# A change to a kernel

A Trainium2 kernel in raw Bass. Each change is traced through the code before it is run; then its result is given, and at the end why.

## The inputs

From the reference program:

~~~python
D_MODEL = 1024
BATCH = 1
SEQ = 256
DEPTH = 1
N_MEM = 256
EPS = 1e-6
FOX_HEADS = 8
FOX_HEAD_DIM = 64
FOX_WIDTH = FOX_HEADS * FOX_HEAD_DIM
Q_BLOCK = 128
GDN_HEADS = 4
GDN_HEAD_DIM = 128
GDN_WIDTH = GDN_HEADS * GDN_HEAD_DIM
CONV_WIDTH = 4
CHUNK = 64
MIX_WIDTH = FOX_WIDTH + GDN_WIDTH
IN_PROJ_SIZES = (FOX_WIDTH, FOX_WIDTH, FOX_WIDTH, FOX_HEADS,
                 GDN_WIDTH, GDN_WIDTH, GDN_WIDTH, GDN_WIDTH, GDN_HEADS, GDN_HEADS)
IN_PROJ_WIDTH = sum(IN_PROJ_SIZES)
SPLIT_POINTS = tuple(np.cumsum(IN_PROJ_SIZES)[:-1].tolist())
MEM_HEADS = 4
MEM_HEAD_DIM = D_MODEL // MEM_HEADS
D_FF = 2816
FFN_RESIDUAL_WEIGHT = 0.5
CONV_WIDTH_2 = D_MODEL
CONV_TAPS = 31
DIFF_HEADS = 8
DIFF_HEAD_DIM = 64
DIFF_V_DIM = 2 * DIFF_HEAD_DIM
QK_WIDTH = DIFF_HEADS * 2 * DIFF_HEAD_DIM
ATTN_WIDTH = DIFF_HEADS * DIFF_V_DIM
ROPE_THETA = 500000.0
ROPE_DIM = DIFF_HEAD_DIM // 4
IN_SIZES = (CONV_WIDTH_2, CONV_WIDTH_2, QK_WIDTH, QK_WIDTH, ATTN_WIDTH, D_MODEL, D_MODEL)
def setup_inputs(seed=0):
    out = dict(first_inputs(seed))
    for name, value in second_inputs(seed + 1).items():
        if name != "x":
            out[name + "_2"] = value
    return out
def setup_inputs(seed=0):
    import zlib
    import numpy as np
    out = dict(_drawn_inputs(seed))
    spreads = {}
    factors = {'ffn1_post_norm': 3.338,
     'gdn_out_norm': 3.304,
     'mix_post_norm': 2.901,
     'mem_pre_norm': 3.858,
     'mem_kv_norm': 2.733,
     'mem_post_norm': 3.343,
     'ffn2_pre_norm': 4.346,
     'ffn2_post_norm': 6.842,
     'norm1_g_2': 6.874,
     'conv_dw_b_2': 64.0,
     'conv_ln_g_2': 43.695,
     'conv_ln_b_2': 64.0,
     'b_pw2_2': 64.0,
     'q_norm_g_2': 8.0,
     'k_norm_g_2': 8.0,
     'lambda_q1_2': 64.0,
     'lambda_k1_2': 64.0,
     'lambda_q2_2': 8.0,
     'lambda_k2_2': 8.0,
     'subln_g_2': 39.775,
     'norm2_g_2': 6.784,
     'router_bias_2': 8.0}
    for name, (base, spread) in spreads.items():
        noise = np.random.default_rng([zlib.crc32(name.encode()), seed]).standard_normal(out[name].shape)
        drawn = base * np.exp(spread * noise) if base else spread * noise
        out[name] = __import__('jax').numpy.asarray(drawn.astype(out[name].dtype))
    for name, factor in factors.items():
        out[name] = (out[name] * factor).astype(out[name].dtype)
    return out
~~~

## The kernel

This version passes the check below. Parts that the changes do not touch are left out, as marked.

~~~python
from contextlib import ExitStack
import math
import numpy as np
import concourse.bass as bass
from concourse import mybir
F32 = mybir.dt.float32
F32R = mybir.dt.float32r
I32 = mybir.dt.int32
ALU = mybir.AluOpType
ACT = mybir.ActivationFunctionType
AX = mybir.AxisListType
P = 128
D = 1024
DC = D // P
S = 256
# ... lines 16 to 31 left out
        self.eng, self.own, self.count = eng, own, {}
    def __call__(self, ins, sem=None):
# ... lines 34 to 37 left out
class Queue:
    def __init__(self, eng, full, free):
        self.eng, self.full, self.free, self.n = eng, full, free, 0
    def fill(self):
        if self.n >= 8:
            self.eng.wait_ge(self.free, self.n - 7)
        self.n += 1
        return (self.n - 1) % 8
    def take(self):
        self.n += 1
        self.eng.wait_ge(self.full, self.n)
        return (self.n - 1) % 8
# ... lines 50 to 65 left out
def program(nc, A, out, ctx):
# ... lines 67 to 71 left out
    def sb(name, shape, dt=F32):
        return ctx.enter_context(nc.sbuf_tensor(name, shape, dt))
    ring = [sb(f"ring{i}", [P, SLOT]) for i in range(NS)]
    wide = [r[:, 0:DC * 512].rearrange("p (c n) -> p c n", c=DC) for r in ring]
    down = [r[:, DC * 512:SLOT].rearrange("p (f n) -> p f n", f=2) for r in ring]
    h = sb("h", [P, T, D])
    xn = sb("xn", [P, T, D])
    xT = sb("xT", [P, DC, S])
    ident = sb("ident", [P, P])
    tri1 = sb("tri1", [P, 2 * P])
    tri, ones = tri1[:, 0:P], tri1[:, P:2 * P]
    tri_chunk = sb("tri_chunk", [P, P])
    ones_chunk = sb("ones_chunk", [P, P])
    causal = sb("causal", [P, P])
    causal_chunk = sb("causal_chunk", [P, P])
    levels = sb("levels", [P, LEVELS, P])
    earlier = sb("earlier", [P, 8, 8])
    eps = sb("eps", [P, 1])
    stat = sb("stat", [P, 32])
    sm = sb("sm", [P, 528])
    gainb = [sb(f"gainb{i}", [P, D]) for i in range(2)]
    preg = sb("preg", [P, 5, DC])
    arena = sb("arena", [P, ARENA])
    ps = [ctx.enter_context(nc.psum_tensor(f"bank{i}", [P, 512], F32)) for i in range(8)]
# ... lines 96 to 104 left out
    def carve(start, *shape):
        end = start + int(np.prod(shape))
        assert end <= ARENA, (start, shape)
        return view(arena, start, shape), end
    def every(ap, *shape):
        for _ in shape:
            ap = ap.unsqueeze(1)
        return ap.to_broadcast([ap.shape[0], *shape, ap.shape[-1]])
    def along(ap, n):
        ap = ap.unsqueeze(len(ap.shape))
        return ap.to_broadcast([*ap.shape[:-1], n])
    psum_full, psum_free = sem("psum_full"), sem("psum_free")
# ... lines 117 to 127 left out
    class Pe:
        def __init__(self, eng):
            self.eng, self.q = eng, Queue(eng, psum_full, psum_free)
# ... lines 131 to 136 left out
        def get(self):
            self.sets += 1
            self.eng.wait_ge(operands_set, self.sets)
        def released(self):
            release.append((psum_full, self.q.n))
    class Vec:
        def __init__(self, eng):
            self.eng, self.do = eng, Steps(eng, v_step)
            self.q = Queue(eng, psum_full, psum_free)
            self.outs = self.gains = 0
        def feed(self):
            self.eng.sem_inc(operands_set, 1)
# ... lines 149 to 169 left out
        def get(self):
            self.ins += 1
            self.eng.wait_ge(scalar_in, self.ins)
# ... lines 173 to 201 left out
    def vec_residual(v, banks, weight):
# ... lines 203 to 207 left out
        for t in range(T):
            for n in range(2):
                at = slice(n * 512, (n + 1) * 512)
# ... lines 211 to 215 left out
    def vec_to_features(v, dst, chunks, gain=None, tell=True):
        for c in range(0, chunks, 2):
            b = v.q.take()
            if gain is None:
                v.do(v.eng.tensor_copy(dst[:, c:c + 2, :], view(ps[b], 0, (2, S))), psum_free)
            else:
                for k in range(2):
                    v.do(v.eng.tensor_scalar(dst[:, c + k, :], ps[b][:, k * S:(k + 1) * S],
                                             gain[:, c + k:c + k + 1], None, ALU.mult),
                         psum_free if k else None)
        if tell:
            v.feed()
    def pe_to_features(pe, src, chunks):
        for c in range(0, chunks, 2):
            b = pe.q.fill()
# ... lines 231 to 234 left out
            ins.then_inc(psum_full, 1)
# ... lines 236 to 238 left out
    def pe_tokens(pe, lhs, n=512, bias=None):
        w = wide[pe.slot()]
        for t in range(T):
            b = pe.q.fill()
# ... lines 243 to 247 left out
            ins.then_inc(psum_full, 1)
        pe.released()
    def pe_features(pe, rhs):
        w = wide[pe.slot()]
        for f in range(0, 4, 2):
            b = pe.q.fill()
# ... lines 254 to 258 left out
            ins.then_inc(psum_full, 1)
        pe.released()
# ... lines 261 to 276 left out
    class Sp:
        def __init__(self, eng):
            self.eng, self.block = eng, 0
        def load(self, parts):
# ... lines 281 to 284 left out
            pairs = parts(b % NS)
            assert len(pairs) == LOADS
            for dst, src in pairs:
                self.eng.dma_start(dst, src).then_inc(loaded[b % NS], 16)
# ... lines 289 to 295 left out
    addr = {t: nc.lookup_mloc(x).addr for t, x in (("arena", arena), ("xn", xn), ("xT", xT))}
# ... lines 297 to 307 left out
    x_low = parts_at("x_low", "xT", 0, DC, S)
# ... lines 309 to 318 left out
    def vec_cut_x(v):
        v.do(v.eng.tensor_copy(x_high[:], xT[:]))
        v.do(v.eng.tensor_tensor(x_low[:], xT[:], x_high[:].bitcast(F32), ALU.subtract))
        v.feed()
# ... lines 323 to 430 left out
    def dense(tag, gain_at):
# ... lines 432 to 437 left out
        def vec_part(v):
            vec_norm(v, h)
            v.feed()
            vec_to_features(v, xT, DC, preg[:, gain_at], False)
# ... lines 442 to 448 left out
        def sp_part(sp):
# ... lines 450 to 452 left out
            for i in range(NF):
                at = slice(i * FB, (i + 1) * FB)
# ... lines 455 to 476 left out
    def mixer():
# ... lines 478 to 522 left out
        cw_rows = sb("gdn_tap_rows", [12, 4, P])
        ogain = sb("gdn_gain", [P, GD])
# ... lines 525 to 531 left out
        def pe_part(pe):
# ... lines 533 to 537 left out
            b = pe.q.fill()
            for t in range(T):
                for c in range(DC):
                    ins = mm(ps[b][:, t * 16:(t + 1) * 16], xT[:, c, t * P:(t + 1) * P],
                             w[:, c, 0:16], start=c == 0, stop=c == DC - 1)
            ins.then_inc(psum_full, 1)
            pe.released()
            b = pe.q.fill()
            for i in range(4):
                ins = tr(ps[b][:, 12 * i:12 * i + 12], cw_rows[:, i, :], ident[0:12, 0:12])
            ins.then_inc(psum_full, 1)
            for _ in range(5):
                pe_features(pe, xT)
            for _ in range(2):
                pe_tokens(pe, xT)
            pe.get()
            b = pe.q.fill()
# ... lines 555 to 562 left out
            ins.then_inc(psum_full, 1)
            for hd in range(0, FH, 2):
                b = pe.q.fill()
                for k in range(2):
                    one = fg[:, 0, hd + k:hd + k + 1].to_broadcast([P, P])
                    two = fg[:, 1, hd + k:hd + k + 1].to_broadcast([P, P])
# ... lines 569 to 571 left out
                ins.then_inc(psum_full, 1)
            for t in range(T):
                kw = (t + 1) * P
                for heads in bank_heads(t, FH):
                    b = pe.q.fill()
                    for k, hd in enumerate(heads):
                        r = slice(FD * (hd % 2), FD * (hd % 2 + 1))
# ... lines 579 to 581 left out
                    ins.then_inc(psum_full, 1)
            pe.get()
            for t in range(T):
                for c in range(0, 12, 4):
                    b = pe.q.fill()
# ... lines 587 to 589 left out
                    ins.then_inc(psum_full, 1)
            for t in range(T):
                pe.get()
                blocks = [(hd, k) for hd in range(FH) for k in range(t + 1)]
                for i in range(0, len(blocks), 4):
                    b = pe.q.fill()
# ... lines 596 to 598 left out
                    ins.then_inc(psum_full, 1)
            pe.get()
            for t in range(T):
                b = pe.q.fill()
# ... lines 603 to 607 left out
                ins.then_inc(psum_full, 1)
            for t in range(T):
                b = pe.q.fill()
                for hd in range(GH):
                    ins = mm(ps[b][:, hd * P:(hd + 1) * P],
                             fg[:, t, 8 + hd:9 + hd].to_broadcast([P, P]), tri_chunk[:],
                             start=True, stop=True)
                ins.then_inc(psum_full, 1)
            pe.get()
            for src in (qkv[:, :, 0:4, :], qkv[:, :, 4:8, :], kb, qd):
                for t in range(T):
                    b = pe.q.fill()
                    for hd in range(GH):
                        ins = tr(ps[b][:, hd * P:(hd + 1) * P], src[:, t, hd, :], ident[:])
                    ins.then_inc(psum_full, 1)
            pe.get()
            for rhs in (kbT, qT):
                for t in range(T):
                    b = pe.q.fill()
                    for hd in range(GH):
                        at = slice(t * P, (t + 1) * P)
                        ins = mm(ps[b][:, hd * P:(hd + 1) * P], kT[:, hd, at], rhs[:, hd, at],
                                 start=True, stop=True)
                    ins.then_inc(psum_full, 1)
            def four(lhs, rhs):
                for t in range(T):
                    b = pe.q.fill()
# ... lines 635 to 637 left out
                    ins.then_inc(psum_full, 1)
# ... lines 639 to 648 left out
            for n in range(S // CH):
                t, r0 = n // 2, CH * (n % 2)
                r = slice(r0, r0 + CH)
                at = slice(t * P + r0, t * P + r0 + CH)
                if n:
                    pe.get()
                    b = pe.q.fill()
# ... lines 656 to 658 left out
                    ins.then_inc(psum_full, 1)
                pe.get()
                b = pe.q.fill()
# ... lines 662 to 667 left out
                ins.then_inc(psum_full, 1)
                if n < S // CH - 1:
                    b = pe.q.fill()
# ... lines 671 to 673 left out
                    ins.then_inc(psum_full, 1)
# ... lines 675 to 678 left out
            pe_product(pe, xT)
        def vec_part(v):
# ... lines 681 to 685 left out
            v.feed()
            vec_to_features(v, xT, DC, preg[:, 1])
# ... lines 688 to 720 left out
            for dst in (fv, gz):
                for t in range(T):
                    b = v.q.take()
                    do(cp(dst[:, t, :], ps[b][:]), psum_free)
# ... lines 725 to 733 left out
            v.feed()
# ... lines 735 to 759 left out
            v.feed()
# ... lines 761 to 765 left out
            for t in range(T):
                v.answer()
                v.feed()
# ... lines 769 to 772 left out
            v.feed()
# ... lines 774 to 803 left out
            v.feed()
            for dst in (qT, kT, kbT, qdT):
                for t in range(T):
                    b = v.q.take()
                    do(cp(dst[:, :, t * P:(t + 1) * P], view(ps[b], 0, (GH, P))), psum_free)
            v.feed()
            for dst in (LT, dec):
                for t in range(T):
                    b = v.q.take()
                    do(tt(dst[:, t], view(ps[b], 0, (GH, P)), dec[:, t], ALU.mult), psum_free)
# ... lines 814 to 821 left out
            for k in range(LEVELS):
                for t in range(T):
                    do(tt(Mb[:, t], LT[:, t], every(levels[:, k, :], GH), ALU.mult))
                v.feed()
                four(lambda t, b: cp(T1[:, t], b))
                v.feed()
# ... lines 828 to 833 left out
            v.feed()
            four(lambda t, b: cp(u[:, t], b))
            four(lambda t, b: cp(wT[:, t], b))
            for n in range(S // CH):
                t, r0 = n // 2, CH * (n % 2)
                r = slice(r0, r0 + CH)
                if n:
                    v.feed()
                    b = v.q.take()
                    do(tt(u[r, t], u[r, t], view(ps[b], 0, (GH, P))[r], ALU.subtract), psum_free)
                v.feed()
# ... lines 845 to 863 left out
            v.feed()
            vec_to_features(v, xT, DC)
# ... lines 866 to 917 left out
    def memory():
# ... lines 919 to 931 left out
        def pe_transposes(pe):
# ... lines 933 to 935 left out
            pe.released()
# ... lines 937 to 943 left out
        def act_squares(a):
            rows, normed = mem_rows()
            a.get()
            for t in range(T):
                a.do(a.eng.activation(normed[:, t], rows[:, t], ACT.Square,
# ... lines 949 to 952 left out
        def act_scale(a):
            rows, normed = mem_rows()
            a.get()
            for t in range(T):
                a.do(a.eng.activation(normed[:, t], rows[:, t], ACT.Copy,
# ... lines 958 to 965 left out
        def pe_part(pe):
# ... lines 967 to 975 left out
            for _ in range(2):
                pe_features(pe, xT)
            pe.get()
            for t in range(T):
                for hd in range(0, MH, 2):
                    b = pe.q.fill()
# ... lines 982 to 986 left out
                    ins.then_inc(psum_full, 1)
            for t in range(T):
                pe.get()
                for hd in range(0, MH, 2):
                    b = pe.q.fill()
# ... lines 992 to 996 left out
                    ins.then_inc(psum_full, 1)
            pe.get()
            for c in range(0, DC, 2):
                b = pe.q.fill()
# ... lines 1001 to 1005 left out
                ins.then_inc(psum_full, 1)
            pe.get()
            pe_product(pe, oT)
        def vec_part(v):
            e, do = v.eng, v.do
            vec_norm(v, h)
            v.feed()
            def take(dst, n):
                for c in range(0, DC, 2):
                    b = v.q.take()
                    do(e.tensor_copy(dst[:, c:c + 2, :], view(ps[b], 0, (2, S))), psum_free)
# ... lines 1017 to 1021 left out
            vec_to_features(v, xT, DC, preg[:, 2])
            take(qT, 4)
            v.feed()
# ... lines 1025 to 1033 left out
            for t in range(T):
# ... lines 1035 to 1037 left out
                v.feed()
            for t in range(T):
                for hd in range(0, MH, 2):
                    b = v.q.take()
                    do(e.tensor_copy(
                        softT[:, hd:hd + 2, :, t * P:(t + 1) * P].rearrange(
                            "p h m q -> p (h m) q"), view(ps[b], 0, (4, P))), psum_free)
            v.feed()
            take(oT, 4)
            v.feed()
            vec_product_residual(v, 1.0)
        def act_part(a):
            act_norm(a, h)
            a.get()
            for t in range(T):
                for hd in range(MH):
                    a.do(a.eng.activation(soft[:, t, hd, :], soft[:, t, hd, :], ACT.Exp,
                                          bias=mx[:, t, hd:hd + 1],
                                          accum_out=den[:, t, hd:hd + 1]))
                a.put()
            act_product_norm(a)
        def sp_part(sp):
            for lo in (0, 512):
                sp.project("mem_w_kv", lo)
            for lo in (1024, 1536):
                sp.project("mem_w_kv", lo)
            for lo in (0, 512):
                sp.project("mem_w_q", lo)
            for lo in (0, 512):
                sp.project("mem_w_o", lo, natural=True)
        ahead = dict(pe_transposes=pe_transposes, vec_squares=vec_squares, vec_scale=vec_scale,
                     act_squares=act_squares, act_scale=act_scale, sp_rows=sp_rows,
                     vec_transposed=vec_transposed)
        return (pe_part, vec_part, act_part, sp_part), ahead
# ... lines 1072 to 1110 stand in the diff
            v.do(v.eng.tensor_tensor(xn[:, t], xn[:, t], shift, ALU.add))
        v.feed()
    def vec_gated_product(v, banks, gate):
        for t in range(T):
            for n in range(2):
                at = slice(n * 512, (n + 1) * 512)
                v.do(v.eng.tensor_tensor(xn[:, t, at], banks(t, n)[:], gate[:, at], ALU.mult))
        v.do(v.eng.tensor_tensor(h[:], h[:], xn[:], ALU.add))
    def hybrid():
        TAPS, MAPS, HD, HEADS = 31, 16, 64, 8
        LAMBDA0 = 0.8 - 0.6 * math.exp(0.0)
        u, e = carve(0, DC, TAPS - 1 + S)
        acc, e = carve(e, DC, S)
        qk0 = e
        qk, e = carve(e, 2 * T, MAPS, HD)
        val, e = carve(e, T, D)
        qk_T0 = e
        qT, e = carve(e, HEADS, S)
        kT, e = carve(e, HEADS, S)
        assert e <= BIAS0
        sq = view(arena, qk_T0, (2 * T, MAPS, HD))
        rot_a, rot_b = (view(arena, qk_T0 + i * 512, (2 * T, MAPS, 8)) for i in range(2))
        tap_rows = arena[0:TAPS + 3, qk0 + 2048:qk0 + 2048 + D]
        soft, e = carve(0, MAPS * 3 * P)
        tiles = [soft[:, 0:MAPS * P].rearrange("p (m k) -> p m k", m=MAPS),
                 soft[:, MAPS * P:].rearrange("p (m k) -> p m k", m=MAPS)]
        softT, e = carve(e, 2 * HEADS, P)
        y_attn = qT.rearrange("p c s -> p (c s)").rearrange("p (t n) -> p t n", t=T)
        gate_conv = kT.rearrange("p c s -> p (c s)").rearrange("p (t n) -> p t n", t=T)
        gate_attn = val
        gate_stage, e = carve(0, T, D)
        gate1, e = carve(e, D)
# ... lines 1143 to 1149 left out
        ang, trig, turns = f32s(128, 2, T, 8), f32s(160, 2, T, 8), f32s(192, 2, T, 8)
        pos, lam, mean = f32s(224, T), f32s(226, 4), f32s(230, T)
        var, oss = f32s(232, T), f32s(236, T, HEADS)
        params_E = sb("hybrid_params", [P, 8 * HD + 8])
        pv = lambda lo, n: params_E[:, lo:lo + n]
        dw_b, ln_g, ln_b = (taps[:, :, TAPS + i] for i in range(3))
        qg, kg, lams, sub_g = pv(0, 64), pv(64, 64), pv(128, 256), pv(384, 128)
        inv_freq = pv(512, 8)
        pos_i = sb("positions", [P, T], I32)
        params.extend([(qg, A["q_norm_g_2"][0].partition_broadcast(P)),
                       (kg, A["k_norm_g_2"][0].partition_broadcast(P)),
                       (sub_g, A["subln_g_2"][0].partition_broadcast(P)),
                       (pos_i[:], A["positions_2"][0].rearrange("(t p) -> p t", p=P))])
        params.extend((lams[:, i * HD:(i + 1) * HD], A[n][0].partition_broadcast(P))
                      for i, n in enumerate(("lambda_q1_2", "lambda_k1_2", "lambda_q2_2",
                                             "lambda_k2_2")))
        taps_loaded = sem("tap_rows_loaded")
        conv_step = sem("conv_step")
        THETA, ROT = 500000.0, 16
        def pool_part(eng, g, gains_before):
            if gains_before:
                eng.wait_ge(gain_used, gains_before)
            g(eng.memset(bias_rows, 0.0))
            eng.dma_start(bias_rows[0:6], A["b_ada_2"].rearrange("l (j n) -> (l j) n", j=6))\
               .then_inc(bias_loaded, 16)
            eng.dma_start(bias_rows[6:7], A["b_pw2_2"]).then_inc(bias_loaded, 16)
            eng.dma_start(tap_rows[0:TAPS], A["conv_dw_2"][0]).then_inc(taps_loaded, 16)
            for i, name in enumerate(("conv_dw_b_2", "conv_ln_g_2", "conv_ln_b_2")):
                eng.dma_start(tap_rows[TAPS + i:TAPS + i + 1], A[name]).then_inc(taps_loaded, 16)
        def pe_part(pe):
# ... lines 1180 to 1187 stand in the diff
            b = pe.q.fill()
            for c in range(DC):
                ins = tr(ps[b][:, c * ROWS:(c + 1) * ROWS], tap_rows[:, c * P:(c + 1) * P],
                         ident[0:ROWS, 0:ROWS])
            ins.then_inc(psum_full, 1)
            pe.get()
            for _ in range(4):
                pe_features(pe, xT)
            for _ in range(6):
                pe_tokens(pe, xT)
            pe_product(pe, xT)
            pe.get()
            for t in range(T):
                for c in range(0, DC, 4):
                    b = pe.q.fill()
                    for k in range(4):
                        ins = tr(ps[b][:, k * P:(k + 1) * P], acc[:, c + k, t * P:(t + 1) * P],
                                 ident[:])
                    ins.then_inc(psum_full, 1)
            pe_product(pe, xT)
            pe.get()
            for i in range(2):
                pe_to_features(pe, lambda c, t: qk[:, i * T + t].rearrange(
                    "p m d -> p (m d)")[:, c * P:(c + 1) * P], HEADS)
            pe.get()
            pe_to_features(pe, lambda c, t: convT[:, t, c * P:(c + 1) * P], DC)
            pe.get()
            for n in range(2):
                pe_tokens(pe, acc, bias=(ident[:, 6:7].to_broadcast([P, P]),
                                         bias_rows[:, n * 512:(n + 1) * 512]))
            for t in range(T):
                kw = (t + 1) * P
                for maps in bank_heads(t, MAPS):
                    b = pe.q.fill()
                    for k, m in enumerate(maps):
                        r = slice(HD * (m % 2), HD * (m % 2 + 1))
                        ins = mm(ps[b][:, k * kw:(k + 1) * kw],
                                 qT[r, m // 2, t * P:(t + 1) * P], kT[r, m // 2, 0:kw],
                                 start=True, stop=True)
                    ins.then_inc(psum_full, 1)
            for t in range(T):
                pe.get()
                blocks = [(hd, k) for hd in range(HEADS) for k in range(t + 1)]
                for i in range(0, len(blocks), 4):
                    b = pe.q.fill()
                    for n, (hd, k) in enumerate(blocks[i:i + 4]):
                        ins = tr(ps[b][:, n * P:(n + 1) * P],
                                 tiles[t][:, 2 * hd, k * P:(k + 1) * P], ident[:])
                    ins.then_inc(psum_full, 1)
                pe.get()
                for h0 in range(0, HEADS, 4):
                    b = pe.q.fill()
                    for n in range(4):
                        hd = h0 + n
                        for k in range(t + 1):
# ... lines 1243 to 1249 stand in the diff
            pe_product(pe, xT)
        def vec_part(v):
            e, do = v.eng, v.do
            tt, ts, cp, stt = e.tensor_tensor, e.tensor_scalar, e.tensor_copy, \
                e.scalar_tensor_tensor
            v.ask()
            v.answer()
            v.feed()
            for i in range(8):
                f = float(np.float32(THETA) ** np.float32(-2.0 * i / ROT))
                do(e.memset(inv_freq[:, i:i + 1], f))
            do(cp(pos, pos_i[:]))
            for t in range(T):
                do(ts(ang[:, 0, t], inv_freq, pos[:, t:t + 1], None, ALU.mult))
            do(cp(ang[:, 1], ang[:, 0]))
            do(ts(turns[:, 0], ang[:, 0], 1.0 / (2 * math.pi), None, ALU.mult))
            do(ts(turns[:, 1], ang[:, 1], 1.0 / (2 * math.pi), 0.25, ALU.mult, ALU.add))
            do(ts(turns, turns, 1.5 * 2 ** 23, None, ALU.add))
            do(ts(turns, turns, -1.5 * 2 ** 23, None, ALU.add))
            left = 2 * math.pi
            for bits in (2.0 ** -5, 2.0 ** -15, None):
                part = float(np.float32(left)) if bits is None else round(left / bits) * bits
                left -= part
                do(stt(ang, turns, -part, ang, ALU.mult, ALU.add))
            do(ts(ang[:, 1], ang[:, 1], math.pi / 2, None, ALU.add))
            top = float(np.nextafter(np.float32(math.pi), np.float32(0)))
            do(ts(ang, ang, top, -top, ALU.min, ALU.max))
            for i in range(2):
                a_, b_ = (lams[:, (2 * i + j) * HD:(2 * i + j + 1) * HD] for j in range(2))
                do(tt(a_, a_, b_, ALU.mult))
# ... lines 1280 to 1285 left out
            vec_to_features(v, xT, DC, tell=False)
            b = v.q.take()
            do(cp(taps, view(ps[b], 0, (DC, ROWS))), psum_free)
            v.feed()
# ... lines 1290 to 1313 left out
            for i in range(3):
                for n in range(2):
                    for t in range(T):
                        b = v.q.take()
                        if i < 2:
                            dst = qk[:, i * T + t, n * 8:(n + 1) * 8, :]
                            do(cp(dst, view(ps[b], 0, (8, HD))), psum_free)
# ... lines 1321 to 1325 left out
            v.feed()
# ... lines 1327 to 1343 left out
            v.feed()
# ... lines 1345 to 1367 left out
            v.feed()
# ... lines 1369 to 1373 left out
            v.feed()
            for n in range(2):
                for t in range(T):
                    b = v.q.take()
                    do(cp(convT[:, t, n * 512:(n + 1) * 512], ps[b][:]), psum_free)
            e.wait_ge(gate_stored, 32)
            for t in range(T):
                kw = (t + 1) * P
                for maps in bank_heads(t, MAPS):
                    b = v.q.take()
                    m0 = maps[0]
                    do(cp(tiles[t][:, m0:maps[-1] + 1:2, :], view(ps[b], 0, (len(maps), kw))),
                       psum_free)
                diag = tiles[t][:, :, t * P:kw]
                do(tt(diag, diag, every(causal[:], MAPS), ALU.add))
                do(e.tensor_reduce(mx[:, t], tiles[t], AX.X, ALU.max))
                do(ts(mx[:, t], mx[:, t], -HD ** -0.5, None, ALU.mult))
                v.ask()
            for t in range(T):
                kw = (t + 1) * P
                v.answer()
                do(e.reciprocal(den[:, t], den[:, t]))
                do(ts(den[:, t, 1::2], den[:, t, 1::2], lam[:, 2:3], None, ALU.mult))
                do(tt(tiles[t], tiles[t], along(den[:, t], kw), ALU.mult))
                do(tt(tiles[t][:, 0::2, :], tiles[t][:, 0::2, :], tiles[t][:, 1::2, :], ALU.add))
                v.feed()
                for i in range(0, HEADS * (t + 1), 4):
                    b = v.q.take()
                    do(cp(softT[:, i:i + 4, :], view(ps[b], 0, (4, P))), psum_free)
                v.feed()
                for c in range(0, D, 512):
                    b = v.q.take()
                    do(cp(y_attn[:, t, c:c + 512], ps[b][:]), psum_free)
            v.ask()
            for t in range(T):
                heads = y_attn[:, t].rearrange("p (h d) -> p h d", h=HEADS)
                scratch = gate_stage[:, t].rearrange("p (h d) -> p h d", h=HEADS)
                do(tt(scratch, heads, heads, ALU.mult))
                do(e.tensor_reduce(oss[:, t], scratch, AX.X, ALU.add))
            v.ask()
            v.answer()
            do(e.reciprocal(oss, oss))
            do(ts(oss, oss, 1.0 - LAMBDA0, None, ALU.mult))
            for t in range(T):
                heads = y_attn[:, t].rearrange("p (h d) -> p h d", h=HEADS)
                do(tt(heads, heads, along(oss[:, t], P), ALU.mult))
                do(tt(heads, heads, every(sub_g, HEADS), ALU.mult))
            e.wait_ge(gate_back, 32)
            do(tt(convT[:], convT[:], gate_conv, ALU.mult))
# ... lines 1423 to 1429 stand in the diff
            vec_gated_product(v, lambda t, n: ps[got[2 * n + t]], gate1)
            v.give_back(4)
            e.sem_inc(arena_free, 1)
        def act_part(a):
            f, do = a.eng.activation, a.do
            a.get()
            do(f(cT[:], cT[:], ACT.Silu))
            a.put()
            a.get()
            do(f(lam[:, 0:2], lam[:, 0:2], ACT.Exp))
            do(f(trig, ang, ACT.Sin))
            a.put()
            act_norm(a, h)
            a.get()
            do(f(u[:, :, TAPS - 1:], u[:, :, TAPS - 1:], ACT.Sigmoid))
            a.put()
            a.get()
            do(f(ss, ss, ACT.Sqrt, bias=eps[:], scale=1.0 / HD))
            a.put()
            gate_to_dram(a, 0)
            a.get()
            for t in range(T):
                do(f(gate_scratch[:], convT[:, t], ACT.Square, accum_out=var[:, t:t + 1]))
            do(f(var, var, ACT.Sqrt, bias=eps[:], scale=1.0 / D))
            a.put()
            gate_to_dram(a, 1)
            a.get()
            for c in range(0, DC, 2):
                bank = a.bank()
                for k in range(2):
# ... lines 1460 to 1480 left out
                for t in range(T):
                    a.do(a.eng.activation(gate_stage[:, t, n * 512:(n + 1) * 512], a.bank()[:],
                                          ACT.Sigmoid))
            a.put()
            a.eng.dma_start(hybrid_gates[i], gate_stage).then_inc(gate_stored, 16)
        gate_scratch = view(arena, qk_T0 + HEADS * S, (D,))
        def sp_part(sp):
            sp_mod(sp, SCALE1)
            sp_mod(sp, SHIFT1)
            for lo in range(0, 7 * D, 512):
                sp.project("w_in_2", lo)
            for lo in (0, 512):
                sp.project("w_pw2_2", lo, natural=True)
            sp_mod(sp, GATE1)
            for lo in (0, 512):
                sp.project("w_out_2", lo)
        return (pe_part, vec_part, act_part, sp_part), pool_part
    if "E" in STAGES:
        STAGE_PARTS["E"], pool_E = hybrid()
    def experts():
        GROUPS, PER, TOP_GROUPS, SCALE = 8, 8, 4, 2.5
        router, e = carve(ff_end, DC, N_EXP)
        gate2 = gainb[(len(gain_order)) % 2][:]
        scale2, e = carve(e, D)
        shift2, e = carve(e, D)
        gates, e = carve(e, T, N_EXP)
        scores, e = carve(e, T, N_EXP)
        choice, e = carve(e, T, N_EXP)
        left, e = carve(e, T, N_EXP)
        best, e = carve(e, T, GROUPS, 8)
# ... lines 1511 to 1516 stand in the diff
        router_loaded, gates_stored = sem("router_loaded"), sem("gates_stored")
        gate_loaded = [sem(f"gate_row_loaded{i}") for i in range(NS)]
        hidden_set = ff_sems("moe")[2]
        NB = N_EXP + 1
        base = []
        def pool_part(eng, g, load_bias):
            if not load_bias:
                eng.wait_ge(arena_free, 1)
            if load_bias:
                g(eng.memset(bias_rows, 0.0))
                eng.dma_start(bias_rows[0:6], A["b_ada_2"].rearrange("l (j n) -> (l j) n", j=6))\
                   .then_inc(bias_loaded, 16)
                eng.dma_start(bias_rows[6:7], A["b_pw2_2"]).then_inc(bias_loaded, 16)
            eng.dma_start(router, weight("w_router_2").rearrange("(p c) n -> p c n", c=DC))\
               .then_inc(router_loaded, 16)
            eng.dma_start(bias64, A["router_bias_2"][0].partition_broadcast(P))\
               .then_inc(router_loaded, 16)
            eng.wait_ge(gates_stored, 16)
            def gate_row(x, slot):
                eng.dma_start(gate_rows[:, slot, :].unsqueeze(1),
                              gates_dram[bass.ds(x, 1), :].partition_broadcast(P))\
                   .then_inc(gate_loaded[slot], 16)
            for x in range(NS):
                gate_row(x, x)
            with eng.Fori(0, N_EXP // NS - 1) as j:
                for i in range(NS):
                    eng.wait_ge(hidden_set, 2 * (NS * j + i + 1) + 2)
                    gate_row(NS * j + NS + i, i)
        def pe_part(pe):
# ... lines 1546 to 1554 stand in the diff
            pe.eng.wait_ge(router_loaded, 32)
            b = pe.q.fill()
            for t in range(T):
                for c in range(DC):
# ... lines 1559 to 1565 stand in the diff
                ins = tr(ps[b][0:N_EXP, t * P:(t + 1) * P], gates[:, t, :], ident[:])
            ins.then_inc(psum_full, 1)
            base.append(pe.block)
            pe_ff(pe, "moe", NB)
        def vec_part(v):
            e, do = v.eng, v.do
            tt, ts, cp = e.tensor_tensor, e.tensor_scalar, e.tensor_copy
            if "E" not in STAGES:
                v.ask()
                v.answer()
# ... lines 1576 to 1593 stand in the diff
            v.ask()
            v.answer()
            e.wait_ge(router_loaded, 32)
            do(tt(choice, scores, every(bias64, T), ALU.add))
            for t in range(T):
                for g_ in range(GROUPS):
                    do(e.max(best[:, t, g_, :], choice[:, t, g_ * PER:(g_ + 1) * PER]))
            do(tt(gsum, best[:, :, :, 0], best[:, :, :, 1], ALU.add))
            for t in range(T):
                mine, other = along(gsum[:, t], GROUPS), every(gsum[:, t], GROUPS)
                do(tt(more[:, t], other, mine, ALU.is_equal))
                do(tt(more[:, t], more[:, t], earlier[:], ALU.mult))
                do(tt(left[:, t].rearrange("p (a b) -> p a b", a=GROUPS), other, mine, ALU.is_gt))
                do(tt(more[:, t], more[:, t],
                      left[:, t].rearrange("p (a b) -> p a b", a=GROUPS), ALU.add))
            do(e.tensor_reduce(rank, more, AX.X, ALU.add))
            do(ts(rank, rank, TOP_GROUPS - 0.5, NEG, ALU.is_gt, ALU.mult))
            for t in range(T):
                by_group = choice[:, t].rearrange("p (g e) -> p g e", g=GROUPS)
                do(tt(by_group, by_group, along(rank[:, t], PER), ALU.add))
                do(e.max(best[:, t, 0, :], choice[:, t]))
                do(e.match_replace(left[:, t], best[:, t, 0, :], choice[:, t], 2 * NEG))
            do(tt(left, left, choice, ALU.not_equal))
            do(tt(gates, scores, left, ALU.mult))
            do(e.tensor_reduce(total, gates, AX.X, ALU.add))
# ... lines 1619 to 1627 stand in the diff
            vec_cut_x(v)
            e.wait_ge(gates_stored, 16)
            vec_ff(v, "moe", NB, base[0], gate_loaded)
            vec_gated_product(v, ff_bank, gate2)
        def act_part(a):
            if "E" not in STAGES:
                a.get()
                a.do(a.eng.activation(cT[:], cT[:], ACT.Silu))
                a.put()
            act_norm(a, h)
            a.get()
            a.do(a.eng.activation(scores, left, ACT.Sigmoid))
            a.put()
            a.get()
            a.eng.dma_start(gates_dram, gatesT[0:N_EXP]).then_inc(gates_stored, 16)
            a.eng.wait_ge(gates_stored, 16)
            act_ff(a, "moe", NB, base[0])
        def sp_part(sp):
            sp_mod(sp, SCALE2)
            sp_mod(sp, SHIFT2)
            sp_mod(sp, GATE2)
            gu = A["w_exp_gu_2"].rearrange("l e (p c) n -> (l e) p c n", c=DC)
            dn = A["w_exp_down_2"].rearrange("l e (f p) n -> (l e) p f n", p=P)
            def parts(x):
                return lambda s: [
                    (wide[s][:, 0:4, :].unsqueeze(1),
                     gu[bass.ds(x, 1), :, 0:4, :].rearrange("e p c n -> p e c n")),
                    (wide[s][:, 4:8, :].unsqueeze(1),
                     gu[bass.ds(x, 1), :, 4:8, :].rearrange("e p c n -> p e c n")),
                    (down[s].unsqueeze(1), dn[bass.ds(x, 1)].rearrange("e p f n -> p e f n"))]
            sg = weight("w_sh_gu_2").rearrange("(p c) n -> p c n", c=DC)
# ... lines 1659 to 1661 left out
            for b in range(1, NS):
                sp.load(parts(b - 1))
            low_set = ff_weight_sems("moe")[1]
            with sp.eng.Fori(0, N_EXP // NS - 1) as j:
                for i in range(NS):
                    sp.eng.wait_ge(low_set[2], NS * j + i + 1)
                    s = (base[0] + i) % NS
                    for dst, src in parts(NS * j + NS + i - 1)(s):
                        sp.eng.dma_start(dst, src).then_inc(loaded[s], 16)
            sp.block += N_EXP - NS
            sp.load(parts(N_EXP - 1))
# ... lines 1673 to 1689 left out
        eng.wait_ge(consts, 1)
        eng.wait_ge(x_loaded, 16)
        eng.wait_ge(gains_loaded, 16 * PRE_GAINS)
        for i, (_, vec_part, _, _) in enumerate(stages):
            if i == min(1, len(stages) - 1):
                eng.wait_ge(consts, 2)
                eng.wait_ge(params_loaded, 16 * (len(params) - PRE_GAINS))
            vec_part(v)
        v.ask()
    @block.scalar
    def _(eng):
        a = Act(eng)
        for i, (dst, src) in enumerate(params):
            eng.dma_start(dst, src, allow_slow_non_contiguous=True)\
               .then_inc(gains_loaded if i < PRE_GAINS else params_loaded, 16)
        eng.wait_ge(consts, 1)
        for i, (_, _, act_part, _) in enumerate(stages):
            if i == min(1, len(stages) - 1):
                eng.wait_ge(consts, 2)
                eng.wait_ge(params_loaded, 16 * (len(params) - PRE_GAINS))
            act_part(a)
        a.get()
        eng.dma_start(out.rearrange("b (t p) d -> p (b t) d", p=P), h[:]).then_inc(out_done, 16)
        eng.wait_ge(out_done, 16)
    @block.gpsimd
    def _(eng):
        g = Steps(eng, g_step)
        def select(ap, pattern, base, mult, op, fill):
            g(eng.affine_select(out=ap, in_=ap, pattern=pattern, compare_op=op, fill=fill,
                                base=base, channel_multiplier=mult))
# ... lines 1720 to 1725 stand in the diff
        g(eng.memset(tri1[:], 1.0))
        select(tri, [[1, P]], 0, -1, ALU.is_ge, 0.0)
        g(eng.memset(tri_chunk[:], 1.0))
        select(tri_chunk[:], [[1, P]], 0, -1, ALU.is_ge, 0.0)
        g(eng.memset(tri_chunk[half, rest], 0.0))
        g(eng.memset(ones_chunk[:], 0.0))
        g(eng.memset(ones_chunk[half, half], 1.0))
        g(eng.memset(ones_chunk[rest, rest], 1.0))
        g(eng.memset(causal[:], 0.0))
        select(causal[:], [[-1, P]], 0, 1, ALU.is_ge, NEG)
        g(eng.memset(causal_chunk[:], 0.0))
        select(causal_chunk[:], [[1, P]], 0, -1, ALU.is_ge, NEG)
        g(eng.memset(causal_chunk[half, rest], NEG))
        g(eng.memset(earlier[:], 1.0))
        select(earlier[:], [[1, 8], [-1, 8]], 0, 0, ALU.is_gt, 0.0)
        g(eng.memset(levels[:], 0.0))
        for k in range(LEVELS):
            w = 1 << k
            part = levels[:, k, :].rearrange("p (i c) -> p i c", c=2 * w)[:, :, w:2 * w]
            g(eng.memset(part, 1.0))
            select(part, [[-2 * w, P // (2 * w)], [0, w]], 0, 1, ALU.is_ge, 0.0)
            select(part, [[2 * w, P // (2 * w)], [0, w]], w, -1, ALU.is_gt, 0.0)
        eng.sem_inc(consts, 1)
        for k, name in enumerate(gain_order):
            if k >= 2:
                eng.wait_ge(gain_used, k - 1)
            eng.dma_start(gainb[k % 2][:], A[name][0].partition_broadcast(P))\
               .then_inc(gain_loaded[k % 2], 16)
        if "E" in STAGES:
            pool_E(eng, g, gain_order.index("norm1_g_2"))
# ... lines 1756 to 1776 left out
~~~

## The check

Each version is built for the chip and then run in the instruction-level simulator with its race detector on. The run must end, and the outputs must be finite and agree with the reference within bounds. A version can fail by a data race, a semaphore race, a deadlock, NaN or inf, wrong values, a read of memory that it has not written, or a refusal by the build. The simulator fills memory that was never written with NaN and refuses most reads of bytes that still belong to an earlier tile.

## Change 1, to the kernel above

~~~diff
--- before.py
+++ after.py
@@ -1072,39 +1072,56 @@
     STAGE_PARTS["C"], MEM = memory()
     SHIFT1, SCALE1, GATE1, SHIFT2, SCALE2, GATE2 = range(6)
     cT = sb("cT", [P, DC])
+    parts_E = xT[:, 0:4, :].rearrange("p (n k) s -> p n (k s)", n=2)
+    group_heads = sb("group_heads", [P, 1])
     BIAS0 = ARENA - D
     bias_rows, _ = carve(BIAS0, D)
     bias_loaded = sem("bias_rows_loaded")
     arena_free = sem("stage_E_left_arena")
     if "E" in STAGES or "F" in STAGES:
         params.append((cT[:], A["c_2"][0].rearrange("(p c) -> p c", c=DC)))
-    def pe_mod(pe, which, halves=(0, 1)):
+    GROUPS4 = 4
+    def pe_mod(pe, which, parts, halves=(0, 1)):
         for n in halves:
             w = wide[pe.slot()]
             b = pe.q.fill()
             for c in range(DC):
-                pe.eng.matmul(ps[b][:], cT[:, c:c + 1].to_broadcast([P, P]), w[:, c, :],
-                              start=c == 0, stop=False)
+                k = c % GROUPS4
+                rows = slice(32 * k, 32 * (k + 1))
+                ins = pe.eng.matmul(ps[b][rows, :], cT[:, c:c + 1].to_broadcast([P, 32]),
+                                    w[:, c, :], start=c < GROUPS4, stop=c >= DC - GROUPS4)
+            ins.then_inc(psum_full, 1)
+            pe.released()
+        for n in halves:
+            pe.get()
+            b = pe.q.fill()
             pe.eng.matmul(ps[b][:], ident[:, which:which + 1].to_broadcast([P, P]),
-                          bias_rows[:, n * 512:(n + 1) * 512], start=False, stop=True)\
-                  .then_inc(psum_full, 1)
-            pe.released()
+                          bias_rows[:, n * 512:(n + 1) * 512], start=True, stop=False)
+            pe.eng.matmul(ps[b][:], group_heads[:].to_broadcast([P, P]), parts[:, n, :],
+                          start=False, stop=True).then_inc(psum_full, 1)
+    def vec_mod_parts(v, parts, halves=(0, 1)):
+        for n in halves:
+            b = v.q.take()
+            v.do(v.eng.tensor_copy(parts[:, n, :], ps[b][:]), psum_free)
+            v.feed()
     def sp_mod(sp, which):
         for n in range(2):
             sp.project("w_ada_2", which * D + n * 512)
-    def vec_mod(v, dst):
+    def vec_mod(v, dst, parts):
+        vec_mod_parts(v, parts)
         for n in range(2):
             b = v.q.take()
             v.do(v.eng.tensor_copy(dst[:, n * 512:(n + 1) * 512], ps[b][:]), psum_free)
     def vec_ada_norm(v, scale, shift):
         vec_norm(v, h)
         g = v.gain()
+        vec_mod_parts(v, parts_E)
         for n in range(2):
             at = slice(n * 512, (n + 1) * 512)
             b = v.q.take()
             v.do(v.eng.scalar_tensor_tensor(scale[:, at], ps[b][:], 1.0, g[:, at],
                                             ALU.add, ALU.mult), psum_free)
-        vec_mod(v, shift)
+        vec_mod(v, shift, parts_E)
         v.eng.sem_inc(gain_used, 1)
         for t in range(T):
             v.do(v.eng.tensor_tensor(xn[:, t], xn[:, t], scale, ALU.mult))
@@ -1180,8 +1197,8 @@
             mm, tr = pe.eng.matmul, pe.eng.transpose
             pe.get()
             pe.eng.wait_ge(bias_loaded, 32)
-            pe_mod(pe, SCALE1)
-            pe_mod(pe, SHIFT1)
+            pe_mod(pe, SCALE1, parts_E)
+            pe_mod(pe, SHIFT1, parts_E)
             pe.get()
             pe_to_features(pe, strided(xn), DC)
             pe.eng.wait_ge(taps_loaded, 64)
@@ -1243,7 +1260,7 @@
                             ins = mm(ps[b][:, n * P:(n + 1) * P], softT[:, (t + 1) * hd + k, :],
                                      val[:, k, hd * P:(hd + 1) * P], start=k == 0, stop=k == t)
                     ins.then_inc(psum_full, 1)
-            pe_mod(pe, GATE1)
+            pe_mod(pe, GATE1, parts_E)
             pe.get()
             pe_to_features(pe, strided(y_attn), DC)
             pe.get()
@@ -1423,7 +1440,7 @@
             do(tt(y_attn, y_attn, gate_attn, ALU.mult))
             do(tt(y_attn, y_attn, convT[:], ALU.add))
             v.feed()
-            vec_mod(v, gate1)
+            vec_mod(v, gate1, parts_E)
             vec_to_features(v, xT, DC, tell=False)
             v.feed()
             got = [v.q.take() for _ in range(4)]
@@ -1511,6 +1528,7 @@
         more, e = carve(e, T, GROUPS, GROUPS)
         gatesT, e = carve(e, S)
         bias64, e = carve(e, N_EXP)
+        parts_F, e = carve(e, 2, 512)
         assert e <= BIAS0
         gsum, rank, total = view(sm, 0, (T, GROUPS)), view(sm, 16, (T, GROUPS)), \
             view(sm, 32, (T,))
@@ -1546,9 +1564,9 @@
             mm, tr = pe.eng.matmul, pe.eng.transpose
             pe.get()
             pe.eng.wait_ge(bias_loaded, 32)
-            pe_mod(pe, SCALE2)
-            pe_mod(pe, SHIFT2)
-            pe_mod(pe, GATE2, (0,))
+            pe_mod(pe, SCALE2, parts_F)
+            pe_mod(pe, SHIFT2, parts_F)
+            pe_mod(pe, GATE2, parts_F, (0,))
             pe.get()
             pe_to_features(pe, strided(xn), DC)
             pe.get()
@@ -1559,7 +1577,7 @@
                     ins = mm(ps[b][:, t * N_EXP:(t + 1) * N_EXP], xT[:, c, t * P:(t + 1) * P],
                              router[:, c, :], start=c == 0, stop=c == DC - 1)
             ins.then_inc(psum_full, 1)
-            pe_mod(pe, GATE2, (1,))
+            pe_mod(pe, GATE2, parts_F, (1,))
             pe.get()
             b = pe.q.fill()
             for t in range(T):
@@ -1576,18 +1594,20 @@
             v.feed()
             vec_norm(v, h)
             g = v.gain()
+            vec_mod_parts(v, parts_F)
             for n in range(2):
                 at = slice(n * 512, (n + 1) * 512)
                 b = v.q.take()
                 do(e.scalar_tensor_tensor(scale2[:, at], ps[b][:], 1.0, g[:, at],
                                           ALU.add, ALU.mult), psum_free)
-            vec_mod(v, shift2)
+            vec_mod(v, shift2, parts_F)
             for t in range(T):
                 do(tt(xn[:, t], xn[:, t], scale2, ALU.mult))
                 do(tt(xn[:, t], xn[:, t], shift2, ALU.add))
-            v.feed()
+            vec_mod_parts(v, parts_F, (0,))
             b = v.q.take()
             do(cp(gate2[:, 0:512], ps[b][:]), psum_free)
+            v.feed()
             vec_to_features(v, xT, DC)
             b = v.q.take()
             do(cp(left, view(ps[b], 0, (T, N_EXP))), psum_free)
@@ -1619,9 +1639,10 @@
             do(e.reciprocal(total, total))
             do(ts(total, total, SCALE, None, ALU.mult))
             do(tt(gates, gates, along(total, N_EXP), ALU.mult))
-            v.feed()
+            vec_mod_parts(v, parts_F, (1,))
             b = v.q.take()
             do(cp(gate2[:, 512:D], ps[b][:]), psum_free)
+            v.feed()
             b = v.q.take()
             do(cp(gatesT[0:N_EXP], ps[b][0:N_EXP, 0:S]), psum_free)
             v.ask()
@@ -1720,6 +1741,9 @@
         half = slice(0, P // 2)
         rest = slice(P // 2, P)
         g(eng.memset(eps[:], EPS))
+        g(eng.memset(group_heads[:], 0.0))
+        for k in range(GROUPS4):
+            g(eng.memset(group_heads[32 * k:32 * k + 1], 1.0))
         g(eng.memset(ident[:], 0.0))
         select(ident[:], [[-1, P]], 0, 1, ALU.not_equal, 1.0)
         eng.sem_inc(consts, 1)
~~~

### Trace

1. Hunks, in order.
 - Helpers: `parts_E` aliases `xT[:, 0:4, :]`. `group_heads` [P,1] is new. `pe_mod` uses four 32-row column groups, then a second pass with `pe.get()`. `vec_mod_parts` takes a bank, copies it and feeds, once per half. `vec_mod` and `vec_ada_norm` call it before they take the banks of the second pass.
 - Hybrid PE: SCALE1, SHIFT1 and GATE1 pass `parts_E`.
 - Hybrid vector: `vec_mod(v, gate1, parts_E)`, with the `v.feed()` in front of it unchanged.
 - Experts: `parts_F` (1024 floats) is carved. PE calls pass it. Two `v.feed()` lines move below the gate2 copies, and `vec_mod_parts` is placed before those copies.
 - Pool: `group_heads` memsets before `consts` 1.

2. Product pass of `pe_mod`. c=0 gives k=0, rows 0:32, start true. c=3 gives rows 96:128, start true. c=4 gives rows 0:32, start false, stop true. c=7 gives rows 96:128, stop true, then `then_inc(psum_full, 1)`. Do the four starts in one bank clear each other? The Trainium skill's PSUM page says the zero region is the bank times the quadrants written, so each start clears only its own quadrant. Its tiling text allows different column tiles into one bank and accepts starts at 0/32/64/96. Matmuls complete in program order, so one increment on c=7 covers all eight. All 128 rows are written before the copy.

3. Shapes and arithmetic. `cT[:, c:c+1].to_broadcast([P, 32])` is K=128, M=32, against `w[:, c, :]` with N=512, into [32,512]. `parts_E` is 4*256 = 1024 floats, regrouped as 2 by 512, each half contiguous. Row 32k of the copy holds the sum of chunks k and k+4. `group_heads` is one on rows 0, 32, 64 and 96 and zero elsewhere, so the second product adds each group once. Bias is added with start=True, then parts with start=False in the same bank. The value is right if parts are current when read.

4. Who writes `group_heads`? The pool clears it and sets four rows through `g`, before `eng.sem_inc(consts, 1)`, in the place where `ident` is made. The body of `Steps` and PE's wait on `consts` are left out, so the printed code cannot settle them. `ident` is built after it and before the same increment, so whatever protects `ident` there covers `group_heads` too.

5. Hybrid start, SCALE1 and SHIFT1. PE: fill f0, f1; get, f2; get, f3; then f4, f5; get, f6; get, f7; then `pe.get()` for xn. Vector in `vec_ada_norm`: take f0, copy, feed; take f1, copy, feed; take f2, f3 into scale; take f4, copy, feed; take f5, copy, feed; take f6, f7; the xn arithmetic; feed. The gets meet the feeds one for one, each by meaning. The overwrite of `parts_E` by f4's copy comes after `take` of f2 and f3, so PE's reads of the old parts have completed. The later `vec_to_features(v, xT, ...)` follows f7.

6. `release.append((psum_full, self.q.n))` is recorded once per weight slot, right after that slot's product increment. The later bias bank reads no slot. SP's gate therefore still follows the last reader of the slot.

7. GATE1 in hybrid. Does the same pairing hold? The preceding vector feeds are per t: one for `tiles`, one for `softT`, both matched by the two `pe.get()` calls in PE's attention loop. With t=1 finished, call the feed count F on both sides. The printed vector code to the end of the sub_g scaling has only asks and answers. Then:
 - vector: `do(tt(y_attn, y_attn, convT[:], ALU.add))`, `v.feed()` makes F+1. Inside `vec_mod`: take g0, copy into parts[:,0], feed makes F+2. Take g1, copy into parts[:,1], feed makes F+3. Take g2, g3 into gate1. `vec_to_features(..., tell=False)`, feed makes F+4.
 - PE: `pe_mod(pe, GATE1, parts_E)` fills g0, g1 and `pe.get()` waits for F+1. Then g2 reads parts[:,0]. `pe.get()` waits for F+2, and g3 reads parts[:,1]. The outer `pe.get()` waits for F+3, then `y_attn` transposes; the last waits for F+4.

8. The totals agree (four and four), and in this order nothing hangs. The meanings are shifted by one. F+1 says `y_attn` is ready, yet it releases the read of parts[:,0], whose copy is issued after that feed. F+2 says parts[:,0] is ready, yet it releases the read of parts[:,1].

9. Could another wait close it? `fill` for g2 waits for `psum_free` at n-7, a bank released eight fills back. The parts copies belong to g0 and g1, one and two fills back, so this does not require them. The copy of parts[:,0] waits for `psum_full` of g0, which only orders it after the product and says nothing about the g2 read. Vector waits for g2 only after both copies. So DVE's write of `xT[:, 0:2, :]` and PE's read of it have no ordering chain, and the same holds for `xT[:, 2:4, :]`. The Trainium skill's overview calls the engines independent, joined only by semaphores. PE can finish both products during the long softening of `y_attn`, so F+1 sets it and the copy going at the same time.

10. Experts vector order. SCALE2 and SHIFT2 pair as in step 5. GATE2 half 0: PE fill, get, fill, then get for xn. Vector takes, copies, feeds, takes gate2, and only then `v.feed()`. Half 1: fill, get, fill, then get before the gates transposes. Vector copies, feeds, takes gate2, then feeds. Here the old feed was moved below, and the meanings match. In hybrid it was not.

11. `parts_F` space. `assert e <= BIAS0` depends on `ff_end` and ARENA, both left out, so no total can be formed. It is disjoint from `xT`, which stays live for the router and x. Stage F's bank numbers move by twelve fills; `pe_ff` and `ff_bank` are left out, so their bank rule is not visible.

12. Weighing. The unordered write and read of `parts_E` at GATE1 exist on every schedule, in both halves, and a race detector meets them in stage E, ahead of anything in stage F. Stale values in `xT` would be finite, and wrong output would come only later. The remaining doubts are the hidden arena total and the left-out lines. The forecast is a data race in SBUF on `xT[:, 0:4, :]` between PE and the vector engine.

Verdict before the run: it fails with a data race (chance of passing: 4 in 100).

### Result

The version failed with a data race.

~~~text
RaceCondition: Single-core race (core 0)
READ(xT) without proper synchronization with prior op WRITE(xT) which is DVE instruction #970, but this READ is only synchronized with DVE instructions through #969.
Prior Instruction I-7491 : DVE TensorCopy wait:S[psum_full]>=243 out=[dt.float32@xT_set:[[2048, 128], [1, 512]]] in=[dt.float32@bank2_set:[[512, 128], [1, 512]]]  update:S[psum_free]++1
Current Instruction I-3754 :  PE Matmult out=[dt.float32@bank4_set:[[512, 128], [1, 512]]] in=[dt.float32@xT_set:[[2048, 128], [1, 512]], dt.float32@group_heads_set:[[1, 128], [0, 128]]] start_tensor_calc=False stop_tensor_calc=True tile_size=(128, 128) tile_position=(0, 0)  update:S[psum_full]++1
~~~

## Trying a fix

Steps 7 to 9 found it. PE's `Matmult` I-3754 into `bank4` is g2, reading `parts_E` in `xT`; the unseen `TensorCopy` I-7491, DVE #970, copies g0 from `bank2`. The feed ahead of `vec_mod(v, gate1, parts_E)` covers only through #969, so it must follow that call, as in experts.

~~~diff
--- before.py
+++ after.py
@@ -1440,6 +1440,6 @@
             do(tt(y_attn, y_attn, gate_attn, ALU.mult))
             do(tt(y_attn, y_attn, convT[:], ALU.add))
-            v.feed()
             vec_mod(v, gate1, parts_E)
+            v.feed()
             vec_to_features(v, xT, DC, tell=False)
             v.feed()
~~~

PE's four gets now meet the copy of g0, the copy of g1, finished `y_attn`, and `xT`, in that order. Both bias banks need only the two parts feeds, so the later `y_attn` feed cannot deadlock; feed and bank counts stay the same. The new `xT` write follows the takes of g2 and g3. The remaining risk is stage F, which the first fault hid: twelve extra fills shift its banks, and `pe_ff` and `ff_bank` are left out. Chance of passing: 85 in 100.

The patched version passed the check.

The run confirms the new order and that stage F's bank shift passes; the patched version was not run on a chip. The patch cures the fault and keeps the whole change. It gives up one overlap: the `y_attn` transposes can no longer run beside the copies into `gate1`. "copies g0 from `bank2`" is likely, not shown: the message prints no offset, and g1 with g3 would be two banks apart as well.

## Why change 1 failed

The deciding rule comes from the code: `operands_set` is a plain count, so waits and feeds pair by order, whatever each feed was meant to say. Before the change, `pe_mod` had no `pe.get()` and read no copy made by the vector engine, so the one feed for `y_attn` met the one get before its transposes. The Trainium skill's overview has engines ordered only by semaphores, so a chip could read stale or half-written parts and compute a wrong gate (not run).

The trace in hindsight. The forecast was right, by the real cause. Step 7 decided it by counting feeds F+1 to F+4 against the gets; step 8 named the shift by one, and step 9 excluded `psum_free` as a substitute. Recounted: four feeds and four gets at GATE1, and twelve added fills before `pe_ff`, agree with the code. Steps 4 and 11 rested on left-out lines (`Steps`, PE's wait on `consts`, ARENA, `pe_ff`). The patched version keeps those parts of the change and passed, which settles for the checker the arena total, the bank shift and the four-group product. The claim in step 9 that PE can finish both products during vector's work is a timing guess that the verdict does not need.

To carry over. When a change adds waits on a counting semaphore inside a shared helper, pair every wait with its increment by order and by meaning at each call site, since equal totals can hide a shift by one.
